# A change to a kernel

A Trainium2 kernel in raw Bass. Each change is traced through the code before it is run; then its result is given, and at the end why.

## The inputs

From the reference program:

~~~python
D_MODEL = 1024
BATCH = 1
SEQ = 1024
DEPTH = 2
DEC_BATCH = 8
DEC_SEQ = 1
PAST_LEN = 8192
PAGE_SIZE = 128
D_MIX = D_MODEL
S5_WIDTH = D_MIX // 4
S5_GROUP = 16
S5_GROUPS = S5_WIDTH // S5_GROUP
S5_STATE = 64
S5_DT_MIN = 1e-3
S5_DT_MAX = 1e-1
MLA_HEADS = 8
MLA_NOPE = 64
MLA_ROPE = 32
MLA_V = 64
MLA_WIDTH = MLA_HEADS * MLA_V
MLA_Q_LORA = D_MODEL // 4
MLA_KV_LORA = D_MODEL // 8
MLA_SCALE = (MLA_NOPE + MLA_ROPE) ** -0.5
ROPE_THETA = 10000.0
GLA_HEADS = 4
GLA_WIDTH = D_MIX - S5_WIDTH - MLA_WIDTH
GLA_DV = GLA_WIDTH // GLA_HEADS
GLA_DK = GLA_DV // 2
GLA_GATE_RANK = 16
GLA_GATE_NORM = 16.0
GLA_CHUNK = 64
D_FF = 11 * D_MODEL // 4
CONV_W = 3
QBLOCK = 128
RMS_EPS = 1e-6
NEG_INF = -1e30
IN_SPLITS = (S5_WIDTH, MLA_Q_LORA, MLA_KV_LORA, MLA_ROPE, GLA_HEADS * GLA_DK, GLA_HEADS * GLA_DK, GLA_WIDTH, GLA_GATE_RANK, GLA_WIDTH)
D_IN = sum(IN_SPLITS)
kernel_name = 'hymba_style_s5_mla_gla_convglu_step'
~~~

The reference program's inputs, by name, type and shape:

~~~text
x_prompt: float32 [1, 1024, 1024]
x_sample: float32 [8, 1, 1024]
cache_mla_ckv: float32 [2, 640, 128, 128]
cache_mla_krope: float32 [2, 640, 128, 32]
page_table: int32 [8, 64]
state_s5: float32 [2, 8, 16, 64, 2]
state_gla: float32 [2, 8, 4, 32, 64]
state_ffn_conv: float32 [2, 8, 2, 2816]
norm_mix_g: float32 [2, 1024]
w_in: float32 [2, 1024, 1456]
s5_a_re: float32 [2, 16, 64]
s5_a_im: float32 [2, 16, 64]
s5_log_dt: float32 [2, 16]
s5_b_re: float32 [2, 16, 64, 16]
s5_b_im: float32 [2, 16, 64, 16]
s5_c_re: float32 [2, 16, 16, 64]
s5_c_im: float32 [2, 16, 16, 64]
s5_d: float32 [2, 256]
s5_w_glu: float32 [2, 256, 256]
s5_b_glu: float32 [2, 256]
mla_q_norm_g: float32 [2, 256]
mla_w_qb: float32 [2, 256, 768]
mla_kv_norm_g: float32 [2, 128]
mla_w_uk: float32 [2, 128, 8, 64]
mla_w_uv: float32 [2, 128, 8, 64]
gla_w_gate: float32 [2, 16, 128]
gla_b_gate: float32 [2, 128]
gla_norm_g: float32 [2, 256]
w_out: float32 [2, 1024, 1024]
norm_ffn_g: float32 [2, 1024]
w_ffn_in: float32 [2, 1024, 5632]
ffn_conv_w: float32 [2, 3, 2816]
ffn_conv_b: float32 [2, 2816]
w_ffn_out: float32 [2, 2816, 1024]
norm_final_g: float32 [1024]
~~~

## The kernel

This version passes the check below. Parts that the changes do not touch are left out, as marked.

~~~python
import math
# ... lines 2 to 7 stand in the diff
ACT = mybir.ActivationFunctionType
AX = mybir.AxisListType.X
P = 128
D_MODEL = 1024
SEQ = 1024
DEPTH = 2
SAMPLES = 8
PAST_LEN = 8192
PAGE = 128
TOKENS = SEQ + SAMPLES
NSPLIT = 3
NCOL = TOKENS // NSPLIT
KT = D_MODEL // P
S5_GROUPS, S5_CH, S5_STATE = 16, 16, 64
S5_STEP = 8
S5_CHUNKS = SEQ // S5_STEP
HEADS, NOPE, ROPE, V_DIM, LATENT, Q_LORA = 8, 64, 32, 64, 128, 256
MLA_SCALE = (NOPE + ROPE) ** -0.5
GLA_HEADS, GLA_DK, GLA_DV, GLA_RANK, GLA_CHUNK = 4, 32, 64, 16, 64
GLA_NORM = 16.0
D_FF = 2816
FT = D_FF // P
# ... lines 30 to 37 left out
CONSTS = [("ident", P + 112), ("rope_swap", P), ("half_swap", P), ("causal", P), ("gla_mask", P),
          ("head_block", GLA_HEADS * GLA_DV), ("ones", P), ("chunk_reset", TOKENS), ("self_mask", SAMPLES),
          ("sign", 1), ("nsign", 1), ("quarter", 1)]
CONST_AT, _n = {}, 0
for _name, _w in CONSTS:
    CONST_AT[_name] = (_n, _w)
    _n += _w
CONST_COLS = _n
class Steps:
    def __init__(self, eng, sem, base=0):
        self.eng, self.sem, self.base, self.n = eng, sem, base, 0
    def link(self, ins):
        self.n += 1
        ins.then_inc(self.sem, 1)
        self.eng.wait_ge(self.sem, self.base + self.n)
V_MIX, V_FFN, V_FIN, V_CW, V_CB, V_D, V_BGLU, V_QN, V_KVN, V_BG, V_GN = 0, 8, 16, 24, 90, 112, 114, 116, 118, 119, 120
def n3(t):
    return t.rearrange("p (n j) -> p n j", n=NSPLIT)
class Trunk:
    def __init__(self, nc, I, O, scratch):
        self.nc, self.I, self.O, self.scratch = nc, I, O, scratch
# ... lines 59 to 67 stand in the diff
        self.vec = sb("vec", [P, 160])
        self.cbufT = sb("cbufT", [P, FT, 16])
        self.gtail = sb("gtail", [P, FT, 10])
        self.idx_f = sb("idx_f", [P, GROUPS, SAMPLES])
        self.idx_i = sb("idx_i", [P, GROUPS, SAMPLES], I32)
        self.idx_cur = sb("idx_cur", [P, 2, SAMPLES], I32)
        self.small = sb("small", [P, 64])
        self.ps = nc.alloc_psum_tensor("ps", [P, 8, 512], F32)
    def sb(self, name, shape, dt=F32):
        return self.nc.alloc_sbuf_tensor(name, shape, dt)
    def sem(self, name):
        s = self.nc.alloc_semaphore(name)
        self.sems.append(s)
        return s
    def end_stage(self):
        self.nc.clear_and_free_semaphores(self.sems)
        self.nc.all_engine_barrier()
        self.sems = []
    def C(self, name, w=None):
        a, n = CONST_AT[name]
        return self.cst[:, a:a + (w or n)]
    def T(self, i, n=1):
        return self.big[:, i * TOKENS:(i + n) * TOKENS]
    def W(self, a, n):
        return self.wring[:, a:a + n]
    def V(self, c, n=1):
        return self.vec[:, c:c + n]
    def psn(self, b):
        return self.ps[:, b:b + NSPLIT, 0:NCOL]
    def product(self, pe, bank, pairs):
        last = None
        for k, (lhsT, rhs) in enumerate(pairs):
# ... lines 100 to 105 stand in the diff
        s = "abcde"[:len(ap.shape) - 1]
        return ap[bass.ds(self.layer, 1)].rearrange(f"z {' '.join(s)} -> (z {s[0]}) {' '.join(s[1:])}")
    def setup(self):
        nc, I, ps, xT, big, vec, cst, idx_f = self.nc, self.I, self.ps, self.xT, self.big, self.vec, self.cst, self.idx_f
        ident = self.C("ident", P)
        z_load = self.sem("z_load")
        z_x = self.sem("z_x")
        z_tr = self.sem("z_tr")
        z_ev = self.sem("z_ev")
        z_dve = self.sem("z_dve")
        xrow = big[:, 0:QT * D_MODEL].rearrange("p (t d) -> p t d", t=QT)
        xsrow = big[0:SAMPLES, QT * D_MODEL:(QT + 1) * D_MODEL]
        pt_i = self.W(0, GROUPS * SAMPLES).bitcast(I32)
        with nc.Block() as block:
            @block.sync
            def _(sp):
                sp.dma_start(cst[:, :], I["consts"]).then_inc(z_load, 16)
                sp.dma_start(vec[:, V_FIN:V_FIN + KT], I["norm_final_g"].rearrange("(k p) -> p k", p=P)).then_inc(z_load, 16)
                sp.dma_start(xrow, I["x_prompt"].rearrange("b (t p) d -> p (b t) d", p=P)).then_inc(z_x, 16)
# ... lines 125 to 131 left out
            def _(pe):
# ... lines 133 to 135 left out
                for k in range(KT):
                    for half in range(2):
                        if n >= 4:
                            pe.wait_ge(z_ev, n - 3)
                        for t in range(4):
                            last = pe.transpose(ps[:, n % 4, t * P:(t + 1) * P],
                                                xrow[:, half * 4 + t, k * P:(k + 1) * P], ident)
                        last.then_inc(z_tr, 1)
                        n += 1
                for k in range(KT):
                    last = pe.transpose(ps[:, 4, k * 8:k * 8 + 8], xsrow[:, k * P:(k + 1) * P], ident[0:SAMPLES, 0:SAMPLES])
                last.then_inc(z_tr, 1)
            @block.scalar
            def _(act):
                n = 0
                for k in range(KT):
                    for half in range(2):
                        act.wait_ge(z_tr, n + 1)
                        act.activation(xT[:, k, half * 512:half * 512 + 512], ps[:, n % 4, :], ACT.Copy).then_inc(z_ev, 1)
                        n += 1
                act.wait_ge(z_tr, n + 1)
                act.activation(xT[:, :, SEQ:TOKENS], ps[:, 4, 0:64].rearrange("p (k b) -> p k b", b=8), ACT.Copy).then_inc(z_ev, 1)
            @block.vector
            def _(dve):
                s = Steps(dve, z_dve)
# ... lines 161 to 163 left out
                dve.tensor_scalar(idx2, idx2, float(ROWS_PAGE), self.C("quarter"), ALU.mult, ALU.add).then_inc(z_dve, 1)
    def project(self):
        nc, ps, xT, hc, rstd, wring, s5par = self.nc, self.ps, self.xT, self.hc, self.rstd, self.wring, self.s5par
        L, T, V, C = self.of_layer, self.T, self.V, self.C
# ... lines 168 to 186 left out
        cols = [sum(n for _, n, _ in parts) for _, parts in tiles]
        slot = lambda m: wring[:, (m % 4) * D_MODEL:(m % 4 + 1) * D_MODEL].rearrange("p (k c) -> p k c", k=KT)
        w_in = L("w_in").rearrange("(k p) n -> p k n", p=P)
        ones, ident = C("ones"), C("ident", P)
# ... lines 191 to 198 left out
        big = self.big
# ... lines 200 to 206 left out
        craw = tmp[:, 7 * 256:9 * 256].rearrange("p (o m q) -> p o m q", o=2, m=2)
# ... lines 208 to 210 left out
        with nc.Block() as block:
            @block.gpsimd
            def _(pool):
# ... lines 214 to 216 left out
                for name, src in par_in.items():
                    for half in range(2):
                        pool.dma_start(par(name)[half * 64:half * 64 + 64, :], src).then_inc(a_s5in, 16)
                        n += 1
                pool.dma_start(par("DT"), L("s5_log_dt").partition_broadcast(P)).then_inc(a_s5in, 16)
                b_re, b_im = (L(x).rearrange("g p c -> p g c") for x in ("s5_b_re", "s5_b_im"))
                for half, (x, y) in enumerate(((b_re, b_im), (b_im, b_re))):
                    pool.dma_start(B[half * 64:half * 64 + 64], x).then_inc(a_s5in, 16)
                    pool.dma_start(Bsw[half * 64:half * 64 + 64], y).then_inc(a_s5in, 16)
                c_re, c_im = (L(x).rearrange("g c p -> (g c) p") for x in ("s5_c_re", "s5_c_im"))
                for m in range(2):
                    for o, (x, y) in enumerate(((c_re, c_im), (c_im, c_re))):
                        pool.dma_start(craw[:, o, m, 0:64], x[m * P:(m + 1) * P]).then_inc(a_s5in, 16)
                        pool.dma_start(craw[:, o, m, 64:128], y[m * P:(m + 1) * P]).then_inc(a_s5in, 16)
                for dst, name, k in ((V_FFN, "norm_ffn_g", KT), (V_D, "s5_d", 2), (V_BGLU, "s5_b_glu", 2),
                                     (V_QN, "mla_q_norm_g", 2), (V_KVN, "mla_kv_norm_g", 1), (V_BG, "gla_b_gate", 1),
                                     (V_GN, "gla_norm_g", 2), (V_CB, "ffn_conv_b", FT)):
                    pool.dma_start(V(dst, k), L(name).rearrange("(k p) -> p k", p=P)).then_inc(a_s5in, 16)
                for i in range(3):
                    pool.dma_start(V(V_CW + FT * i, FT), L("ffn_conv_w")[i].rearrange("(k p) -> p k", p=P)).then_inc(a_s5in, 16)
            S5_IN = 16 * (5 + 4 + 8 + 8 + 3)
            @block.sync
            def _(sp):
                sp.dma_start(V(V_MIX, KT), L("norm_mix_g").rearrange("(k p) -> p k", p=P)).then_inc(a_vec, 16)
                for m, (_, parts) in enumerate(tiles):
                    if m >= 4:
                        sp.wait_ge(a_mm, m - 3)
                    for src, n, at in parts:
                        sp.dma_start(slot(m)[:, :, at:at + n], w_in[:, :, src:src + n]).then_inc(a_w[m % 4], 16)
            @block.tensor
            def _(pe):
# ... lines 248 to 254 left out
                for m, (dst, parts) in enumerate(tiles):
                    loaded[m % 4] += 16 * len(parts)
                    pe.wait_ge(a_w[m % 4], loaded[m % 4])
                    if m == 0:
                        pe.wait_ge(a_h, KT)
# ... lines 260 to 270 left out
            def _(act):
                for k in range(KT):
                    act.activation(hc[:, k, :], xT[:, k, :], ACT.Square).then_inc(a_sq, 1)
                act.wait_ge(a_var, 1)
                act.activation(rstd[:, :], rstd[:, :], ACT.Sqrt).then_inc(a_sd, 1)
# ... lines 276 to 284 left out
                for m, (dst, _) in enumerate(tiles):
                    act.wait_ge(a_mm, m + 1)
                    act.activation(n3(T(dst)[0:cols[m], :]), self.psn(3 * (m % 2))[0:cols[m]], ACT.Copy).then_inc(a_ev, 1)
# ... lines 288 to 290 left out
            def _(dve):
                s = Steps(dve, a_dve)
                dve.wait_ge(a_stat, 1)
                dve.tensor_scalar(n3(rstd[:, :]), self.psn(3), 1.0 / D_MODEL, EPS, ALU.mult, ALU.add).then_inc(a_var, 1)
# ... lines 295 to 300 left out
                TT, TS = dve.tensor_tensor, dve.tensor_scalar
                dve.wait_ge(a_s5in, S5_IN)
                dve.sem_inc(a_s5z, 1)
# ... lines 304 to 321 left out
                dve.sem_inc(a_s5z, 1)
# ... lines 323 to 369 left out
    def s5(self):
        nc, ps, hc, big = self.nc, self.ps, self.hc, self.big
        L, T, V, C, W, par = self.of_layer, self.T, self.V, self.C, self.W, self.par
        ident, half_swap = C("ident", P), C("half_swap")
# ... lines 374 to 421 left out
        with nc.Block() as block:
            @block.sync
            def _(sp):
                sp.dma_start(wglu, L("s5_w_glu").rearrange("(k p) c -> p k c", p=P)).then_inc(b_in, 16)
                sp.dma_start(hraw, L("state_s5").rearrange("b g p r -> (b g) (p r)")).then_inc(b_in, 16)
# ... lines 427 to 442 left out
                for m in range(2):
                    rows = sy[m * P:(m + 1) * P]
                    sp.dma_start(yT[:, m, 0:SEQ].rearrange("p (t k) -> p t k", t=S5_STEP), rows[:, :, SAMPLES:YW]).then_inc(b_yt, 16)
                    sp.dma_start(yT[:, m, SEQ:TOKENS], rows[:, 0, 0:SAMPLES]).then_inc(b_yt, 16)
                sp.wait_ge(b_hrow, 2)
                sp.dma_start(L("new_s5_sample").rearrange("b g p r -> (b g) (p r)"), hrow[:, 0, :]).then_inc(b_out, 16)
                sp.dma_start(L("new_s5_prompt").rearrange("b g p r -> (b g) (p r)"), hrow[0:16, 1, :]).then_inc(b_out, 16)
# ... lines 450 to 455 left out
            def _(pe):
# ... lines 457 to 465 left out
                for t in range(S5_STEP):
                    if t == 6:
                        pe.wait_ge(b_ke, 2)
                    bank = (5, 6, 7, 1)[t // 2]
                    at = 16 * (S5_STEP - 1 - t)
# ... lines 471 to 500 left out
                pe.transpose(ps[0:16, 6, P:2 * P], h1[:, 0:16], ident).then_inc(b_ht, 1)
                pe.wait_ge(b_ge, 4)
                pe.wait_ge(b_ye, 6)
                for m in range(2):
                    self.product(pe, 3 * m, [(wglu[:, k, m * P:(m + 1) * P], yT[:, k, :]) for k in range(2)]).then_inc(b_g, 1)
            @block.scalar
            def _(act):
                for m in range(2):
                    act.activation(uP[:, m, 0:SEQ].rearrange("p (s k) -> p s k", s=S5_STEP),
                                   T(m)[:, 0:SEQ].rearrange("p (k s) -> p s k", s=S5_STEP), ACT.Copy).then_inc(b_u, 1)
                    act.activation(uP[:, m, SEQ:TOKENS], T(m)[:, SEQ:TOKENS], ACT.Copy).then_inc(b_u, 1)
                act.wait_ge(b_k, 1)
                act.activation(kst, ps[:, 0, 0:256], ACT.Copy).then_inc(b_ke, 1)
                for q in range(4):
                    act.wait_ge(b_k, 2 + q)
                    act.activation(W1T[:, 4 * q:4 * q + 4, :].rearrange("p g q -> p (g q)"), ps[:, 1 + q, :], ACT.Copy).then_inc(b_ke, 1)
                for i, bank in enumerate((5, 6, 7, 1)):
                    act.wait_ge(b_k, 6 + i)
                    act.activation(Tm[:, :, 2 * i:2 * i + 2, :], ps[:, bank, :].rearrange("p (t g c) -> p g t c", t=2, g=16),
                                   ACT.Copy).then_inc(b_ke, 1)
# ... lines 521 to 523 left out
                act.activation(hd[:, 1, 0:64], hraw.rearrange("p (q r) -> p r q", r=2)[:, 1, :], ACT.Copy).then_inc(b_hd, 1)
# ... lines 525 to 542 left out
            def _(dve):
                s = Steps(dve, b_dve)
                STT, TT = dve.scalar_tensor_tensor, dve.tensor_tensor
# ... lines 546 to 595 left out
    def gla(self):
        nc, ps, hc, big = self.nc, self.ps, self.hc, self.big
        L, T, V, C, W = self.of_layer, self.T, self.V, self.C, self.W
        ident, gmask, hblock = C("ident", P), C("gla_mask"), C("head_block")
# ... lines 600 to 627 left out
        at = [0]
# ... lines 629 to 639 left out
        st = take(8)
# ... lines 641 to 646 left out
        with nc.Block() as block:
# ... lines 648 to 779 left out
            def _(dve):
                s = Steps(dve, c_dve)
                TT, TS, STT = dve.tensor_tensor, dve.tensor_scalar, dve.scalar_tensor_tensor
# ... lines 783 to 851 left out
    def mla_keys(self):
        nc, ps, rstd, big = self.nc, self.ps, self.rstd, self.big
        L, T, V, C, W = self.of_layer, self.T, self.V, self.C, self.W
        ident, ones, swap = C("ident", P), C("ones"), C("rope_swap")
# ... lines 856 to 870 left out
        with nc.Block() as block:
# ... lines 872 to 929 left out
            def _(dve):
                TT, TS, STT = dve.tensor_tensor, dve.tensor_scalar, dve.scalar_tensor_tensor
# ... lines 932 to 948 left out
    def mla_prompt(self):
        nc, ps, hc = self.nc, self.ps, self.hc
        L, T, V, C, W = self.of_layer, self.T, self.V, self.C, self.W
        ident, swap, causal = C("ident", P), C("rope_swap"), C("causal")
# ... lines 953 to 980 left out
        st = W(1152, 16)
# ... lines 982 to 990 left out
        with nc.Block() as block:
# ... lines 992 to 1013 left out
            def _(pe):
                pe.sem_inc(e_mm, PRODUCTS)
                with pe.Fori(0, TURNS) as i:
                    pe.wait_ge(e_wq, i * 112 + 112)
                    pe.wait_ge(e_cat, i + 1)
                    pe.transpose(ps[:, 6, 0:P], wuk, ident).then_inc(e_mm, 1)
                    self.product(pe, 0, [(wqn[:, k, :], T(9 + k)) for k in range(2)]).then_inc(e_mm, 1)
                    self.product(pe, 3, [(wqr[:, k, :], T(9 + k)) for k in range(2)]).then_inc(e_mm, 1)
                    pe.wait_ge(e_ev, i * 4 + 2)
                    self.product(pe, 0, [(swap, qraw)]).then_inc(e_mm, 1)
                    pe.wait_ge(e_uk, i + 1)
                    self.product(pe, 3, [(wukT[:, 0, :], qn)]).then_inc(e_mm, 1)
                    pe.wait_ge(e_rot, i + 1)
                    self.product(pe, 0, [(wukT[:, 1, :], qn)]).then_inc(e_mm, 1)
# ... lines 1028 to 1039 left out
                    def transposes(u):
                        z, q = units[u]
                        pe.wait_ge(e_pn, i * NU + (u + 1))
                        for g in range(banks_of[u]):
                            at = first_bank[u] + g
                            if at >= 2:
                                pe.wait_ge(e_te, i * NBK + (at - 1))
# ... lines 1047 to 1072 left out
            def _(act):
                with act.Fori(0, TURNS) as i:
                    for n, (dst, bank) in enumerate(((qn, 0), (qraw, 3), (qlat[0], 3), (qlat[1], 0))):
                        act.wait_ge(e_mm, (i + 1) * PRODUCTS + (2, 3, 5, 6)[n])
                        act.activation(n3(dst), self.psn(bank), ACT.Copy).then_inc(e_ev, 1)
                    def exponentials(u):
# ... lines 1079 to 1083 left out
                        act.activation(prob[u % 2][:, 0:n], ps[:, 2 * (u % 2):2 * (u % 2) + 2, :].rearrange("p b n -> p (b n)")[:, 0:n],
                                       ACT.Exp, bias=st[:, u % 2:u % 2 + 1], scale=MLA_SCALE,
                                       accum_out=st[:, 2 + u % 2:3 + u % 2]).then_inc(e_p, 1)
                    def output(u):
                        z, q = units[u]
                        act.wait_ge(e_o, i * NU + (u + 1))
                        act.activation(olat[z][:, q * P:(q + 1) * P], ps[:, 6 + u % 2, 0:P], ACT.Copy).then_inc(e_oe, 1)
# ... lines 1091 to 1097 left out
            def _(dve):
                TT, TS = dve.tensor_tensor, dve.tensor_scalar
                dve.memset(wukT, 0.0).then_inc(e_cat, 1)
                dve.wait_ge(e_cat, 1)
                with dve.Fori(0, TURNS) as i:
# ... lines 1103 to 1110 left out
                    TT(qrot, qrot, tmp, ALU.add).then_inc(e_rot, 1)
# ... lines 1112 to 1117 left out
                    def maxima(u):
# ... lines 1119 to 1121 left out
                        two = ps[:, 2 * (u % 2):2 * (u % 2) + 2, :].rearrange("p b n -> p (b n)")
# ... lines 1123 to 1126 left out
                        TS(st[:, u % 2:u % 2 + 1], st[:, 6 + u % 2:7 + u % 2], -MLA_SCALE, None, ALU.mult).then_inc(e_nb, 1)
                    def reciprocals(u):
# ... lines 1129 to 1131 left out
                        dve.reciprocal(st[:, 4 + u % 2:5 + u % 2], st[:, 2 + u % 2:3 + u % 2]).then_inc(e_r, 1)
                    def copies(u):
                        z, q = units[u]
                        for g in range(banks_of[u]):
                            at = first_bank[u] + g
                            w = (min(4 * g + 4, q + 1) - 4 * g) * P
                            dve.wait_ge(e_t, i * NBK + (at + 1))
                            if u >= 2:
                                dve.wait_ge(e_o, i * NU + (u - 1))
                            dve.tensor_copy(pT[u % 2][:, 4 * g * P:4 * g * P + w], ps[:, 4 + at % 2, 0:w]).then_inc(e_te, 1)
# ... lines 1142 to 1157 left out
    def mla_sample(self):
        nc, ps, hc, big = self.nc, self.ps, self.hc, self.big
        L, T, V, C, W = self.of_layer, self.T, self.V, self.C, self.W
        ident = C("ident", P)
# ... lines 1162 to 1182 left out
        at = [0]
# ... lines 1184 to 1200 left out
        st = take(16)[0:64]
# ... lines 1202 to 1211 left out
        with nc.Block() as block:
            @block.sync
            def _(sp):
                sp.dma_start(wuv, L("mla_w_uv").rearrange("l h n -> l (h n)")).then_inc(f_wuv, 16)
            @block.gpsimd
            def _(pool):
# ... lines 1218 to 1220 left out
                def gather(g, slot, first):
                    if not first:
                        pool.wait_ge(f_sc, g)
                    pool.tensor_copy(self.idx_cur[:, slot, :].unsqueeze(1), self.idx_i[:, bass.ds(g, 1), :]).then_inc(f_idx, 1)
                    pool.wait_ge(f_idx, g + 2)
                    for b in range(SAMPLES):
# ... lines 1227 to 1230 left out
                        at = bass.IndirectOffsetOnAxis(self.idx_cur[:, slot, b:b + 1].bitcast(U32), 0)
                        pool.indirect_dma_start(KB[slot][b], None, ckv_rows, at).then_inc(f_k[slot][b], 16)
                        pool.indirect_dma_start(RB[slot][b], None, krope_rows, at).then_inc(f_k[slot][b], 16)
# ... lines 1234 to 1242 left out
            def _(pe):
                x = ps[0:64, 4, 0:SAMPLES]
                pe.matmul(x, W(1024, 64), self.ckv_s, start=True, stop=False)
                pe.matmul(x, W(1088, 64)[0:ROPE], self.kpe_s, start=False, stop=True).then_inc(f_self, 1)
                pe.wait_ge(f_sd, 3)
                pe.transpose(ps[0:8, 6, 0:64], px, ident[0:64, 0:64]).then_inc(f_self, 1)
# ... lines 1249 to 1279 left out
                def values(g, slot):
                    made, free = pe.to_reg(g + 3), pe.to_reg(g + 1)
                    pe.wait_ge(f_q, 2)
                    pe.wait_ge(f_p, made)
                    pe.wait_ge(f_pte, free)
# ... lines 1285 to 1304 left out
                pe.transpose(ps[:, 6, 0:64], out, ident[0:64, 0:64]).then_inc(f_self, 1)
# ... lines 1306 to 1311 left out
            def _(act):
                act.sem_inc(f_kte, 2)
                act.wait_ge(f_sd, 2)
                act.activation(px, px, ACT.Exp, bias=nm[1], scale=MLA_SCALE, accum_out=lsum).then_inc(f_sd, 1)
                def keys(g):
                    for b in range(SAMPLES):
                        act.wait_ge(f_kt, 8 * g + (b + 1))
                        act.wait_ge(f_s, 8 * g + (b + 1))
                        act.activation(ktb[b % 2], ps[:, b % 2, :], ACT.Copy).then_inc(f_kte, 1)
# ... lines 1321 to 1331 left out
                act.activation(oT, ps[:, 6, 0:64], ACT.Copy).then_inc(f_end, 1)
            @block.vector
            def _(dve):
                TT, TS, STT = dve.tensor_tensor, dve.tensor_scalar, dve.scalar_tensor_tensor
                for sem, n in ((f_rte, 2), (f_s, 2), (f_sc, 1), (f_p, 2), (f_pt, 2), (f_pte, 1), (f_pv, 8), (f_oc, 1)):
                    dve.sem_inc(sem, n)
# ... lines 1338 to 1341 left out
                TS(m[1], mx, MLA_SCALE, None, ALU.mult).then_inc(f_sd, 1)
                TS(nm[1], mx, -MLA_SCALE, None, ALU.mult).then_inc(f_sd, 1)
# ... lines 1344 to 1358 left out
                def maxima(g, slot, s):
                    dve.wait_ge(f_sc, g + 2)
                    s.link(dve.reduce_max(mx, ps[0:64, 4 + slot, :], AX))
                    s.link(TS(m[slot], mx, MLA_SCALE, m[1 - slot], ALU.mult, ALU.max))
                    TS(nm[slot], m[slot], -1.0, None, ALU.mult).then_inc(f_nm, 1)
# ... lines 1364 to 1368 left out
                def sums(g, slot, s):
                    dve.wait_ge(f_p, g + 3)
                    s.link(STT(lsum, lsum, alpha[slot], rs[slot], ALU.mult, ALU.add))
                def update(g, slot):
                    dve.wait_ge(f_pv, 8 * g + 16)
                    STT(out, out, alpha[slot], ps[0:64, 7, 0:P], ALU.mult, ALU.add).then_inc(f_oc, 1)
# ... lines 1375 to 1381 left out
                s = Steps(dve, f_dve, 2)
# ... lines 1383 to 1386 left out
                with dve.Fori(0, GR // 2 - 1) as i:
                    s = Steps(dve, f_dve, i * 6 + FIRST)
                    group(2 * i + 1, 1, s)
                    group(2 * i + 2, 0, s)
                assert s.n == 6
                s = Steps(dve, f_dve, FIRST + 6 * (GR // 2 - 1))
# ... lines 1393 to 1396 left out
                TS(out, out, lsum, None, ALU.mult).then_inc(f_end, 1)
                dve.wait_ge(f_self, 5)
                v = ps[:, 5, 0:64].rearrange("p (t z b) -> p t z b", z=2, b=8)
                for z in range(2):
                    rows = slice(64 * z, 64 * z + 64)
                    dve.tensor_copy(hc[rows, 2:6, SEQ:TOKENS], v[rows, :, z, :])
    def project_out(self):
        nc, xT, hc = self.nc, self.xT, self.hc
# ... lines 1405 to 1407 left out
        w_out = self.of_layer("w_out").rearrange("(k p) n -> p k n", p=P)
        slot = lambda m: self.W(m * D_MODEL, D_MODEL).rearrange("p (k c) -> p k c", k=KT)
        with nc.Block() as block:
            @block.sync
            def _(sp):
                with sp.Fori(0, KT // 4) as i:
                    for m in range(4):
                        sp.wait_ge(o_mm, i * 4 + (m + 1))
                        sp.dma_start(slot(m), w_out[:, :, bass.ds(i * 512 + m * P, P)]).then_inc(o_w[m], 16)
            @block.tensor
            def _(pe):
                pe.sem_inc(o_mm, 4)
                with pe.Fori(0, KT // 4) as i:
                    for m in range(4):
                        pe.wait_ge(o_w[m], i * 16 + 16)
                        pe.wait_ge(o_ev, i * 4 + (m + 1))
                        self.product(pe, 3 * (m % 2), [(slot(m)[:, k, :], hc[:, k, :]) for k in range(KT)]).then_inc(o_mm, 1)
            @block.vector
            def _(dve):
                dve.sem_inc(o_ev, 2)
                with dve.Fori(0, KT // 4) as i:
                    for m in range(4):
                        dve.wait_ge(o_mm, i * 4 + (m + 5))
# ... lines 1431 to 1493 stand in the diff
                sp.wait_ge(g_out, 48)
            @block.gpsimd
            def _(pool):
                for x in g:
                    last = pool.memset(x[:, 0:2], 0.0)
                last.then_inc(g_ce, 1)
            @block.tensor
            def _(pe):
                pe.wait_ge(g_in, 16)
                for f in range(FT):
                    last = pe.transpose(ps[:, 6, f * 16:f * 16 + 16], craw[:, f * P:(f + 1) * P], ident[0:16, 0:16])
                last.then_inc(g_ct, 1)
# ... lines 1506 to 1546 stand in the diff
                    act.activation(crow[:, 4 * q * P:4 * q * P + w], ps[0:10, 6 + q % 2, 0:w], ACT.Copy).then_inc(g_te, 1)
# ... lines 1548 to 1590 stand in the diff
        ident, ones = C("ident", P), C("ones")
        h_sq, h_st, h_var, h_sd, h_h = (self.sem(n) for n in ("h_sq", "h_st", "h_var", "h_sd", "h_h"))
        h_tr, h_ev, h_out, h_dve = (self.sem(n) for n in ("h_tr", "h_ev", "h_out", "h_dve"))
        y = big[:, 0:QT * D_MODEL].rearrange("p (t d) -> p t d", t=QT)
        ysm = big[0:SAMPLES, QT * D_MODEL:(QT + 1) * D_MODEL]
        with nc.Block() as block:
            @block.tensor
            def _(pe):
                for k in range(KT):
                    pe.wait_ge(h_sq, k + 1)
                    for n in range(NSPLIT):
                        last = pe.matmul(ps[:, 3 + n, 0:NCOL], ones, hc[:, k, n * NCOL:(n + 1) * NCOL],
                                         start=(k == 0), stop=(k == KT - 1))
                last.then_inc(h_st, 1)
                pe.wait_ge(h_h, KT)
                n = 0
                for t in range(QT + 1):
                    w = P if t < QT else SAMPLES
                    for half in range(2):
                        if n >= 2:
                            pe.wait_ge(h_ev, n - 1)
                        for k in range(4):
                            last = pe.transpose(ps[0:w, n % 2, k * P:(k + 1) * P], hc[:, 4 * half + k, t * P:t * P + w], ident)
# ... lines 1614 to 1616 left out
            def _(act):
                for k in range(KT):
                    act.activation(hc[:, k, :], xT[:, k, :], ACT.Square).then_inc(h_sq, 1)
                act.wait_ge(h_var, 1)
                act.activation(rstd[:, :], rstd[:, :], ACT.Sqrt).then_inc(h_sd, 1)
                n = 0
                for t in range(QT + 1):
                    for half in range(2):
                        act.wait_ge(h_tr, n + 1)
                        dst = y[:, t, half * 512:(half + 1) * 512] if t < QT else ysm[:, half * 512:(half + 1) * 512]
                        act.activation(dst, ps[0:P if t < QT else SAMPLES, n % 2, :], ACT.Copy).then_inc(h_ev, 1)
                        n += 1
            @block.vector
            def _(dve):
                s = Steps(dve, h_dve)
                dve.wait_ge(h_st, 1)
                dve.tensor_scalar(n3(rstd[:, :]), self.psn(3), 1.0 / D_MODEL, EPS, ALU.mult, ALU.add).then_inc(h_var, 1)
                dve.wait_ge(h_sd, 1)
                s.link(dve.reciprocal(rstd[:, :], rstd[:, :]))
                for k in range(KT):
                    dve.scalar_tensor_tensor(hc[:, k, :], xT[:, k, :], V(V_FIN + k), rstd[:, :], ALU.mult, ALU.mult).then_inc(h_h, 1)
# ... lines 1638 to 1646 left out
OUTPUTS = {
    "y_prompt": (1, SEQ, D_MODEL), "y_sample": (SAMPLES, 1, D_MODEL),
    "new_ckv_prompt": (DEPTH, 1, QT, PAGE, LATENT), "new_krope_prompt": (DEPTH, 1, QT, PAGE, ROPE),
    "new_s5_prompt": (DEPTH, 1, S5_GROUPS, S5_STATE, 2), "new_gla_prompt": (DEPTH, 1, GLA_HEADS, GLA_DK, GLA_DV),
    "new_conv_prompt": (DEPTH, 1, 2, D_FF), "new_ckv_sample": (DEPTH, SAMPLES, 1, LATENT),
    "new_krope_sample": (DEPTH, SAMPLES, 1, ROPE), "new_s5_sample": (DEPTH, SAMPLES, S5_GROUPS, S5_STATE, 2),
    "new_gla_sample": (DEPTH, SAMPLES, GLA_HEADS, GLA_DK, GLA_DV), "new_conv_sample": (DEPTH, SAMPLES, 2, D_FF),
}
def trunk(nc, I, O, scratch):
# ... lines 1656 to 1658 left out
    with nc.Fori(0, DEPTH) as layer:
# ... lines 1660 to 1664 left out
def shape_constants():
# ... lines 1666 to 1668 left out
    c["ident"][r, r] = 1
# ... lines 1670 to 1680 left out
    half = ROPE // 2
# ... lines 1682 to 1687 left out
def kernel(**inputs):
# ... lines 1689 to 1694 left out
    I = {n: nc.dram_tensor(f"in_{n}", a.shape, mybir.dt.from_np(a.dtype), kind="ExternalInput").ap() for n, a in arrays.items()}
# ... lines 1696 to 1703 left out
~~~

## The check

Each version is built for the chip and then run in the instruction-level simulator with its race detector on. The run must end, and the outputs must be finite and agree with the reference within bounds. A version can fail by a data race, a semaphore race, a deadlock, NaN or inf, wrong values, a read of memory that it has not written, or a refusal by the build. The simulator fills memory that was never written with NaN and refuses most reads of bytes that still belong to an earlier tile. The race detector takes semaphore waits and drains, with what follows from them, as order. Queue order serves between TensorE's matmuls and transposes, except in the row-tile case below; on another engine it does not order a compute instruction's write after an earlier compute instruction's read, whatever the distance. It also counts as data races, when nothing orders them, two engines on one PSUM bank and 32-partition quadrant, reads included; two matmuls from different row tiles of one tiling mode into one bank and quadrant; and two Pool instructions in which different Q7 cores both read or both write the same 16 partitions, the cores being counted from each operand's start partition. A wait on an engine's compute instruction covers its earlier compute instructions. Most reads of SBUF or PSUM bytes last written under another tensor's name are refused, padding included.

## Change 1, to the kernel above

~~~diff
--- before.py
+++ after.py
@@ -2,6 +2,7 @@
 import concourse.bass as bass
 from concourse import mybir
 F32 = mybir.dt.float32
+F32R = mybir.dt.float32r
 I32 = mybir.dt.int32
 U32 = mybir.dt.uint32
 ALU = mybir.AluOpType
@@ -59,9 +60,24 @@
         self.sems = []
         sb = self.sb
         self.xT = sb("xT", [P, KT, TOKENS])
+        base = (nc.sbuf_base + 31) // 32 * 32
         self.hc = sb("hc", [P, KT, TOKENS])
         self.big = sb("big", [P, FT * TOKENS])
         self.wring = sb("wring", [P, 3 * D_FF])
+        at = lambda name, shape, word, dt=F32R: nc.alloc_sbuf_tensor_at(name, shape, dt, offset=base + 4 * word)
+        two = lambda name, shape, words: [at(f"{name}{i}", shape, w) for i, w in enumerate(words)]
+        hidden = 3 * KT * TOKENS
+        self.streamH = at("streamH", [P, KT, TOKENS], KT * TOKENS)
+        self.streamL = at("streamL", [P, KT, TOKENS], 2 * KT * TOKENS)
+        self.stream_raw = at("stream_raw", [P, KT, TOKENS], hidden, F32)
+        self.hidH = two("hidH", [P, 2, TOKENS], (hidden, hidden + 4 * TOKENS))
+        self.hidL = two("hidL", [P, 2, TOKENS], (hidden + 2 * TOKENS, hidden + 6 * TOKENS))
+        tail = hidden + KT * TOKENS
+        self.upH = two("upH", [P, KT, P], (6176, tail))
+        self.upL = two("upL", [P, KT, P], (6176 + D_MODEL, tail + D_MODEL))
+        self.downH = two("downH", [P, D_MODEL], (tail + 2 * D_MODEL, tail + 4 * D_MODEL))
+        self.downL = two("downL", [P, D_MODEL], (tail + 3 * D_MODEL, tail + 5 * D_MODEL))
+        assert tail + 6 * D_MODEL <= KT * TOKENS + FT * TOKENS + 3 * D_FF
         self.cst = sb("cst", [P, CONST_COLS])
         self.rstd = sb("rstd", [P, TOKENS])
         self.s5par = sb("s5par", [P, 40, S5_GROUPS])
@@ -100,6 +116,16 @@
             for n in range(NSPLIT):
                 last = pe.matmul(self.ps[0:lhsT.shape[1], bank + n, 0:NCOL], lhsT, rhs[:, n * NCOL:(n + 1) * NCOL],
                                  start=(k == 0), stop=(k == len(pairs) - 1))
+        return last
+    def split_product(self, pe, bank, terms, ready=None):
+        last = None
+        for k, (wh, wl, xh, xl) in enumerate(terms):
+            if ready:
+                ready(k)
+            for i, (w, x) in enumerate(((wh, xh), (wl, xh), (wh, xl))):
+                for n in range(NSPLIT):
+                    last = pe.matmul(self.ps[:, bank + n, 0:NCOL], w, x[:, n * NCOL:(n + 1) * NCOL],
+                                     start=(k == 0 and i == 0), stop=(k == len(terms) - 1 and i == 2))
         return last
     def of_layer(self, name):
         ap = self.I[name] if name in self.I else self.O[name]
@@ -1431,63 +1457,89 @@
                         x = xT[:, bass.ds(i * 4 + m, 1), :].rearrange("p o n -> p (o n)")
                         dve.tensor_tensor(n3(x), n3(x), self.psn(3 * (m % 2)), ALU.add).then_inc(o_ev, 1)
     def ffn(self):
-        nc, ps, xT, hc, big, rstd = self.nc, self.ps, self.xT, self.hc, self.big, self.rstd
-        L, T, V, C, W, vec = self.of_layer, self.T, self.V, self.C, self.W, self.vec
+        nc, ps, xT, hc, rstd = self.nc, self.ps, self.xT, self.hc, self.rstd
+        L, V, C, vec = self.of_layer, self.V, self.C, self.vec
         ident, ones = C("ident", P), C("ones")
         g_sq = self.sem("g_sq")
         g_st = self.sem("g_st")
         g_var = self.sem("g_var")
         g_sd = self.sem("g_sd")
+        g_n = self.sem("g_n")
         g_h = self.sem("g_h")
+        g_hl = self.sem("g_hl")
         g_in = self.sem("g_in")
         g_ct = self.sem("g_ct")
         g_ce = self.sem("g_ce")
         g_w = [self.sem(f"g_w{i}") for i in range(2)]
-        g_gate = self.sem("g_gate")
-        g_val = self.sem("g_val")
+        g_wh = [self.sem(f"g_wh{i}") for i in range(2)]
+        g_ws = [self.sem(f"g_ws{i}") for i in range(2)]
+        g_wo = self.sem("g_wo")
+        g_dh = self.sem("g_dh")
+        g_ds = self.sem("g_ds")
+        g_up = [self.sem(f"g_up{i}") for i in range(2)]
         g_gc = self.sem("g_gc")
         g_vc = self.sem("g_vc")
         g_conv = self.sem("g_conv")
         g_gelu = self.sem("g_gelu")
-        g_act = self.sem("g_act")
+        g_ah = self.sem("g_ah")
+        g_al = self.sem("g_al")
+        g_mm = self.sem("g_mm")
+        g_ev = self.sem("g_ev")
         g_tt = self.sem("g_tt")
         g_te = self.sem("g_te")
-        g_wo = [self.sem(f"g_wo{i}") for i in range(2)]
-        g_mm = self.sem("g_mm")
-        g_ev = self.sem("g_ev")
         g_out = self.sem("g_out")
         g_dve = self.sem("g_dve")
-        wslot = [W(i * 2 * D_MODEL, 2 * D_MODEL).rearrange("p (k c) -> p k c", k=KT) for i in range(2)]
-        base = 4 * D_MODEL
-        g = [W(base + i * (TOKENS + 2), TOKENS + 2) for i in range(2)]
-        c = [W(base + 2 * (TOKENS + 2) + i * TOKENS, TOKENS) for i in range(2)]
-        wo = [W(i * D_FF, D_FF).rearrange("p (k c) -> p k c", k=FT) for i in range(2)]
+        work = hc[:, :, :].rearrange("p m n -> p (m n)")
+        raw = [work[:, i * D_MODEL:(i + 1) * D_MODEL].rearrange("p (k c) -> p k c", k=KT) for i in range(2)]
+        raw_down = work[:, 2 * D_MODEL:3 * D_MODEL]
+        g = [work[:, 3 * D_MODEL + i * (TOKENS + 2):3 * D_MODEL + (i + 1) * (TOKENS + 2)] for i in range(2)]
+        c = work[:, 3 * D_MODEL + 2 * (TOKENS + 2):3 * D_MODEL + 2 * (TOKENS + 2) + TOKENS]
         cp = self.small[:, 0:8].rearrange("p (s i) -> p s i", s=2)
-        craw = big[0:16, 0:D_FF]
-        act_all = big[:, :].rearrange("p (f n) -> p f n", f=FT)
-        crow = hc[0:10, 0:3, :].rearrange("p m n -> p (m n)")[:, 0:D_FF]
+        craw, crow = self.big[0:16, 0:D_FF], self.big[0:10, 0:D_FF]
+        normed, sH, sL, upH, upL, downH, downL = (self.stream_raw, self.streamH, self.streamL,
+                                                  self.upH, self.upL, self.downH, self.downL)
         w_up = L("w_ffn_in").rearrange("(k p) n -> p k n", p=P)
         w_down = L("w_ffn_out").rearrange("(k p) n -> p k n", p=P)
         cbuf = self.cbufT[:, :, :].rearrange("p f (b i) -> p f b i", b=SAMPLES)
         cpar = vec[:, V_CW:V_CW + 4 * FT].rearrange("p (i f) -> p f i", i=4)
         TT_BANKS = (FT + 3) // 4
         LINKS = 4
+        PAIRS = FT // 2
+        def last_pair(i):
+            return isinstance(i, int) and i == PAIRS - 1
+        def down_parts(i):
+            if not last_pair(i):
+                return [[x[:, :] for x in part] for part in (downH, downL)]
+            return [[x[:, :, :].rearrange("p k c -> p (k c)") for x in part] for part in (upH, upL)]
+        def pipeline(eng, up, down):
+            up(0, 0)
+            with eng.Fori(0, (PAIRS - 3) // 2) as j:
+                for s in range(2):
+                    up(2 * j + (s + 1), (s + 1) % 2)
+                    down(2 * j + s, s)
+            for i in range(PAIRS - 2, PAIRS):
+                up(i, i % 2)
+                down(i - 1, (i - 1) % 2)
+            down(PAIRS - 1, (PAIRS - 1) % 2)
         with nc.Block() as block:
             @block.sync
             def _(sp):
                 sp.dma_start(craw, L("state_ffn_conv").rearrange("b i f -> (b i) f")).then_inc(g_in, 16)
+                def up_weights(f):
+                    for u in range(2):
+                        sp.wait_ge(g_ws[u], f + 1)
+                        sp.dma_start(raw[u], w_up[:, :, bass.ds(f * P + u * D_FF, P)]).then_inc(g_w[u], 16)
+                def down_weights(f):
+                    sp.wait_ge(g_ds, f + 1)
+                    sp.dma_start(raw_down.unsqueeze(1), w_down[:, bass.ds(f, 1), :]).then_inc(g_wo, 16)
+                for f in range(2):
+                    up_weights(f)
+                with sp.Fori(0, FT - 2) as f:
+                    down_weights(f)
+                    up_weights(f + 2)
+                for f in range(FT - 2, FT):
+                    down_weights(f)
                 sp.dma_start(L("new_conv_sample")[:, 0, :], L("state_ffn_conv")[:, 1, :]).then_inc(g_out, 16)
-                with sp.Fori(0, FT // 2) as i:
-                    for s in range(2):
-                        sp.wait_ge(g_val, i * 2 + (s + 1))
-                        for half in range(2):
-                            sp.dma_start(wslot[s][:, :, half * P:(half + 1) * P],
-                                         w_up[:, :, bass.ds(i * (2 * P) + (half * D_FF + s * P), P)]).then_inc(g_w[s], 16)
-                sp.wait_ge(g_act, FT)
-                with sp.Fori(0, KT // 2) as i:
-                    for s in range(2):
-                        sp.wait_ge(g_mm, i * 2 + (s + 1))
-                        sp.dma_start(wo[s], w_down[:, :, bass.ds(i * (2 * P) + s * P, P)]).then_inc(g_wo[s], 16)
                 sp.wait_ge(g_te, TT_BANKS)
                 sp.dma_start(L("new_conv_prompt").rearrange("b i f -> (b i) f"), crow[0:2]).then_inc(g_out, 16)
                 sp.dma_start(L("new_conv_sample")[:, 1, :], crow[2:10]).then_inc(g_out, 16)
@@ -1506,41 +1558,87 @@
                 for k in range(KT):
                     pe.wait_ge(g_sq, k + 1)
                     for n in range(NSPLIT):
-                        last = pe.matmul(ps[:, 3 + n, 0:NCOL], ones, hc[:, k, n * NCOL:(n + 1) * NCOL],
+                        last = pe.matmul(ps[:, 3 + n, 0:NCOL], ones, normed[:, k, n * NCOL:(n + 1) * NCOL],
                                          start=(k == 0), stop=(k == KT - 1))
                 last.then_inc(g_st, 1)
-                pe.wait_ge(g_h, KT)
-                with pe.Fori(0, FT // 2) as i:
-                    for s in range(2):
-                        pe.wait_ge(g_w[s], i * 32 + 32)
-                        pe.wait_ge(g_gc, i * 2 + (s + 1))
-                        self.product(pe, 3, [(wslot[s][:, k, P:2 * P], hc[:, k, :]) for k in range(KT)]).then_inc(g_gate, 1)
-                        pe.wait_ge(g_vc, i * 2 + (s + 1))
-                        self.product(pe, 0, [(wslot[s][:, k, 0:P], hc[:, k, :]) for k in range(KT)]).then_inc(g_val, 1)
-                pe.wait_ge(g_act, FT)
-                for q in range(TT_BANKS):
-                    if q >= 2:
-                        pe.wait_ge(g_te, q - 1)
-                    for f in range(4 * q, min(4 * q + 4, FT)):
-                        last = pe.transpose(ps[0:10, 6 + q % 2, (f % 4) * P:(f % 4 + 1) * P], self.gtail[:, f, :], ident)
-                    last.then_inc(g_tt, 1)
-                with pe.Fori(0, KT // 2) as i:
-                    for s in range(2):
-                        pe.wait_ge(g_wo[s], i * 16 + 16)
-                        pe.wait_ge(g_ev, i * 2 + (s + 1))
-                        self.product(pe, 3 * s, [(wo[s][:, k, :], act_all[:, k, :]) for k in range(FT)]).then_inc(g_mm, 1)
+                def stream_ready(k):
+                    pe.wait_ge(g_hl, k + 1)
+                def up(i, parity):
+                    for t in range(2):
+                        f = 2 * i + t
+                        for u, (bank, free) in enumerate(((3, g_gc), (0, g_vc))):
+                            pe.wait_ge(g_ws[u], f + 2)
+                            pe.wait_ge(free, f + 1)
+                            if t == 0 and not (isinstance(i, int) and i == 0):
+                                pe.wait_ge(g_ev, 8 * i + (u - 1))
+                            self.split_product(pe, bank, [(upH[u][:, k, :], upL[u][:, k, :], sH[:, k, :], sL[:, k, :])
+                                                          for k in range(KT)],
+                                               stream_ready if isinstance(i, int) and f == 0 and u == 0 else None).then_inc(g_up[u], 1)
+                def down(i, parity):
+                    gone = 2 * i + 4 if not last_pair(i) else FT
+                    dH, dL = down_parts(i)
+                    pe.wait_ge(g_ds, 2 * i + 3)
+                    pe.wait_ge(g_al, 2 * i + 2)
+                    aH, aL = self.hidH[parity], self.hidL[parity]
+                    for n in range(KT):
+                        if n == 0:
+                            pe.wait_ge(g_gc, gone + 1)
+                        if n == 1:
+                            pe.wait_ge(g_vc, gone + 1)
+                        pe.wait_ge(g_ev, 8 * i + (n + 7))
+                        cols = slice(n * P, (n + 1) * P)
+                        self.split_product(pe, 3 * ((n + 1) % 2), [(dH[t][:, cols], dL[t][:, cols], aH[:, t, :], aL[:, t, :])
+                                                                   for t in range(2)]).then_inc(g_mm, 1)
+                def up_last(i, parity):
+                    up(i, parity)
+                    if last_pair(i):
+                        for q in range(TT_BANKS):
+                            pe.wait_ge(g_gc, FT + 1)
+                            if q >= 2:
+                                pe.wait_ge(g_te, q - 1)
+                            for f in range(4 * q, min(4 * q + 4, FT)):
+                                last = pe.transpose(ps[0:10, 6 + q % 2, (f % 4) * P:(f % 4 + 1) * P], self.gtail[:, f, :], ident)
+                            last.then_inc(g_tt, 1)
+                pipeline(pe, up_last, down)
             @block.scalar
             def _(act):
                 for k in range(KT):
-                    act.activation(hc[:, k, :], xT[:, k, :], ACT.Square).then_inc(g_sq, 1)
+                    act.activation(normed[:, k, :], xT[:, k, :], ACT.Square).then_inc(g_sq, 1)
+                def up_split(u, f):
+                    act.wait_ge(g_w[u], f * 16 + 16)
+                    act.activation(upH[u][:, :, :], raw[u], ACT.Copy).then_inc(g_wh[u], 1)
+                up_split(0, 0)
+                up_split(1, 0)
                 act.wait_ge(g_ct, 1)
                 act.activation(self.cbufT[:, :, :].rearrange("p f i -> p (f i)"), ps[:, 6, 0:FT * 16], ACT.Copy).then_inc(g_ce, 1)
                 act.wait_ge(g_var, 1)
                 act.activation(rstd[:, :], rstd[:, :], ACT.Sqrt).then_inc(g_sd, 1)
-                with act.Fori(0, FT // 2) as i:
-                    for s in range(2):
-                        act.wait_ge(g_conv, i * 2 + (s + 1))
-                        act.activation(c[s], c[s], ACT.Gelu_apprx_tanh).then_inc(g_gelu, 1)
+                for k in range(KT):
+                    act.wait_ge(g_n, k + 1)
+                    act.activation(sH[:, k, :], normed[:, k, :], ACT.Copy).then_inc(g_h, 1)
+                def up(i, parity):
+                    for t in range(2):
+                        f = 2 * i + t
+                        last = last_pair(i) and t == 1
+                        act.wait_ge(g_up[0], f + 1)
+                        if not last:
+                            up_split(0, f + 1)
+                        act.wait_ge(g_conv, f + 1)
+                        act.activation(c, c, ACT.Gelu_apprx_tanh).then_inc(g_gelu, 1)
+                        act.wait_ge(g_up[1], f + 1)
+                        if not last:
+                            up_split(1, f + 1)
+                        act.wait_ge(g_vc, f + 2)
+                        act.activation(self.hidH[parity][:, t, :], c, ACT.Copy).then_inc(g_ah, 1)
+                        if not (isinstance(i, int) and i == 0):
+                            down_split(i - 1, t)
+                    if last_pair(i):
+                        for t in range(2):
+                            down_split(i, t)
+                def down_split(i, t):
+                    act.wait_ge(g_wo, i * 32 + (16 * t + 16))
+                    act.activation(down_parts(i)[0][t], raw_down, ACT.Copy).then_inc(g_dh, 1)
+                pipeline(act, up, lambda i, parity: None)
                 for q in range(TT_BANKS):
                     act.wait_ge(g_tt, q + 1)
                     w = min(4, FT - 4 * q) * P
@@ -1548,43 +1646,67 @@
             @block.vector
             def _(dve):
                 TT, TS, STT = dve.tensor_tensor, dve.tensor_scalar, dve.scalar_tensor_tensor
-                for x, n in ((g_val, 2), (g_gc, 1), (g_vc, 1), (g_mm, 2), (g_ev, 2)):
+                for x, n in ((g_ws[0], 1), (g_ws[1], 1), (g_ds, 1), (g_gc, 1), (g_vc, 1), (g_ev, 8)):
                     dve.sem_inc(x, n)
+                def up_split(u, f):
+                    dve.wait_ge(g_wh[u], f + 1)
+                    TT(upL[u][:, :, :], raw[u], upH[u][:, :, :], ALU.subtract).then_inc(g_ws[u], 1)
+                up_split(0, 0)
+                up_split(1, 0)
                 dve.wait_ge(g_st, 1)
                 TS(n3(rstd[:, :]), self.psn(3), 1.0 / D_MODEL, EPS, ALU.mult, ALU.add).then_inc(g_var, 1)
                 dve.wait_ge(g_sd, 1)
                 s0 = Steps(dve, g_dve)
                 s0.link(dve.reciprocal(rstd[:, :], rstd[:, :]))
+                def stream_low(k):
+                    dve.wait_ge(g_h, k + 1)
+                    TT(sL[:, k, :], normed[:, k, :], sH[:, k, :], ALU.subtract).then_inc(g_hl, 1)
                 for k in range(KT):
-                    STT(hc[:, k, :], xT[:, k, :], V(V_FFN + k), rstd[:, :], ALU.mult, ALU.mult).then_inc(g_h, 1)
+                    STT(normed[:, k, :], xT[:, k, :], V(V_FFN + k), rstd[:, :], ALU.mult, ALU.mult).then_inc(g_n, 1)
+                    if k:
+                        stream_low(k - 1)
+                stream_low(KT - 1)
                 dve.wait_ge(g_ce, 2)
-                with dve.Fori(0, FT // 2) as i:
-                    for s in range(2):
-                        f = 2 * i + s
-                        st = Steps(dve, g_dve, i * (2 * LINKS) + (1 + LINKS * s))
-                        dve.tensor_copy(cp[:, s, :].unsqueeze(1), cpar[:, bass.ds(f, 1), :])
-                        dve.wait_ge(g_gate, f + 1)
-                        dve.tensor_copy(n3(g[s][:, 2:]), self.psn(3)).then_inc(g_gc, 1)
+                def up(i, parity):
+                    for t in range(2):
+                        f = 2 * i + t
+                        last = last_pair(i) and t == 1
+                        st = Steps(dve, g_dve, f * LINKS + 1)
+                        dve.tensor_copy(cp[:, t, :].unsqueeze(1), cpar[:, bass.ds(f, 1), :])
+                        dve.wait_ge(g_up[0], f + 1)
+                        dve.tensor_copy(n3(g[t][:, 2:]), self.psn(3)).then_inc(g_gc, 1)
                         dve.wait_ge(g_gc, f + 2)
-                        w = [cp[:, s, j:j + 1] for j in range(4)]
-                        dve.tensor_copy(self.gtail[:, bass.ds(f, 1), :], g[s][:, SEQ:TOKENS + 2].unsqueeze(1))
-                        st.link(TS(c[s], g[s][:, 2:], w[2], w[3], ALU.mult, ALU.add))
-                        st.link(STT(c[s][:, 0:SEQ], g[s][:, 1:SEQ + 1], w[1], c[s][:, 0:SEQ], ALU.mult, ALU.add))
-                        cs = c[s][:, SEQ:TOKENS].unsqueeze(1)
+                        w = [cp[:, t, j:j + 1] for j in range(4)]
+                        dve.tensor_copy(self.gtail[:, bass.ds(f, 1), :], g[t][:, SEQ:TOKENS + 2].unsqueeze(1))
+                        st.link(TS(c, g[t][:, 2:], w[2], w[3], ALU.mult, ALU.add))
+                        st.link(STT(c[:, 0:SEQ], g[t][:, 1:SEQ + 1], w[1], c[:, 0:SEQ], ALU.mult, ALU.add))
+                        cs = c[:, SEQ:TOKENS].unsqueeze(1)
                         st.link(STT(cs, cbuf[:, bass.ds(f, 1), :, 1], w[1], cs, ALU.mult, ALU.add))
-                        st.link(STT(c[s][:, 0:SEQ], g[s][:, 0:SEQ], w[0], c[s][:, 0:SEQ], ALU.mult, ALU.add))
+                        st.link(STT(c[:, 0:SEQ], g[t][:, 0:SEQ], w[0], c[:, 0:SEQ], ALU.mult, ALU.add))
                         STT(cs, cbuf[:, bass.ds(f, 1), :, 0], w[0], cs, ALU.mult, ALU.add).then_inc(g_conv, 1)
-                        dve.wait_ge(g_val, f + 3)
-                        h = act_all[:, bass.ds(f, 1), :].rearrange("p o n -> p (o n)")
+                        if not last:
+                            up_split(0, f + 1)
+                        dve.wait_ge(g_up[1], f + 1)
                         dve.wait_ge(g_gelu, f + 1)
-                        TT(n3(h), self.psn(0), n3(c[s]), ALU.mult).then_inc(g_vc, 1)
-                dve.wait_ge(g_vc, FT + 1)
-                dve.sem_inc(g_act, FT)
-                with dve.Fori(0, KT // 2) as i:
-                    for s in range(2):
-                        dve.wait_ge(g_mm, i * 2 + (s + 3))
-                        x = xT[:, bass.ds(i * 2 + s, 1), :].rearrange("p o n -> p (o n)")
-                        TT(n3(x), n3(x), self.psn(3 * s), ALU.add).then_inc(g_ev, 1)
+                        TT(n3(c), self.psn(0), n3(c), ALU.mult).then_inc(g_vc, 1)
+                        if not last:
+                            up_split(1, f + 1)
+                        dve.wait_ge(g_ah, f + 1)
+                        TT(self.hidL[parity][:, t, :], c, self.hidH[parity][:, t, :], ALU.subtract).then_inc(g_al, 1)
+                        if not (isinstance(i, int) and i == 0):
+                            down_split(i - 1, t)
+                    if last_pair(i):
+                        for t in range(2):
+                            down_split(i, t)
+                def down_split(i, t):
+                    dH, dL = down_parts(i)
+                    dve.wait_ge(g_dh, 2 * i + (t + 1))
+                    TT(dL[t], raw_down, dH[t], ALU.subtract).then_inc(g_ds, 1)
+                def down(i, parity):
+                    for n in range(KT):
+                        dve.wait_ge(g_mm, 8 * i + (n + 1))
+                        TT(n3(xT[:, n, :]), n3(xT[:, n, :]), self.psn(3 * ((n + 1) % 2)), ALU.add).then_inc(g_ev, 1)
+                pipeline(dve, up, down)
     def final(self):
         nc, ps, xT, hc, big, rstd = self.nc, self.ps, self.xT, self.hc, self.big, self.rstd
         C, V = self.C, self.V
~~~

### Trace

1. Hunks in order.
   - The first adds the `F32R` name.
   - The next places `streamH/L`, `stream_raw`, `hidH/L`, `upH/L` and `downH/L` by offset over `hc`, `big` and `wring`.
   - `split_product` is new: three matmul passes per term, into three banks.
   - The `ffn` header has new semaphores `g_n, g_hl, g_wh, g_ws, g_wo, g_dh, g_ds, g_up, g_ah, g_al`. The work buffers `raw`, `raw_down`, `g`, `c` move into `hc`, and `craw`/`crow` into `big`.
   - A `pipeline` helper drives pairs of hidden tiles.
   - The SP queue gets interleaved `up_weights`/`down_weights` loads.
   - PE gets `up`, `down`, `up_last`. ACT and DVE get the splits, the convolution and the residual adds.

2. Layout in fp32 words from `base`. `hc` takes 0..8256, `big` 8256..30960, `wring` 30960..39408. `streamH` is 8256..16512, `streamL` 16512..24768, `stream_raw` 24768..33024; the four hid tensors of 2064 words exactly tile `stream_raw`. `tail` = 33024; the last down tensor ends at 39168, below 39408. In `hc`, `raw` is 0..2048, `raw_down` 2048..3072, `g` 3072..5140, `c` 5140..6172, `upH[0]` 6176..7200, `upL[0]` 7200..8224. No overlap among these inside `hc`.

3. Does `streamH` collide with `craw`, both at word 8256? ACT writes `sH` only after `act.wait_ge(g_ct, 1)`, and `g_ct` is on the last transpose that reads `craw`. `crow` is written by ACT after `g_tt`, which PE raises after its last up product, so the `sH` reads are finished. Both are written and read under the name `big`. Closed.

4. Stream preparation. ACT squares into `normed`, PE sums into banks 3 to 5, DVE reads them after `g_st`. The STT that overwrites `normed` follows `g_st` and `g_sd`. ACT copies `sH` after `g_n`, DVE subtracts after `g_h`, and PE's first product waits on `g_hl` per k. That also places bank 3's first reuse after the DVE statistics read.

5. Bank reuse between up and down. `g_ev` starts at 8. Before `up(i)` the downs through i-2 have run, so the total is 8i; the last bank-3 add (n=6) makes 8i-1 and the last bank-0 add (n=7) makes 8i. The waits `8 * i + (u - 1)` are exactly these. In `down`, n needs the add of n-2: 8 + 8i + n - 1 = 8i+n+7, as written. The up readers are covered by `gone + 1` = 2i+5 (for the last pair `FT` + 1) on `g_gc` and `g_vc`. Consistent.

6. Buffer `c` over one tile: the DVE taps raise `g_conv`, ACT applies gelu and raises `g_gelu`, DVE multiplies and raises `g_vc`, ACT copies to `hidH` after `g_vc` f+2, and DVE subtracts after `g_ah` f+1. The next tile's first write of `c` comes after `dve.wait_ge(g_gc, f + 2)`, on a later DVE instruction than that subtract, which covers the read. No race there.

7. Are the weight halves the right ones? Before, bank 3 (gate, into `g`) used `wslot[..., P:2 * P]`, loaded with `half * D_FF` at half=1, so columns from D_FF. Now `up_weights` loads `raw[u]` from `f * P + u * D_FF`, and PE's pairing `((3, g_gc), (0, g_vc))` gives bank 3 to u=0, so columns from 0. DVE still copies bank 3 into `g` and convolves it. The gate and value are exchanged. This gives finite wrong values if the run gets to the end.

8. Now the SP queue, by hand. `g_ws[0]`, `g_ws[1]` and `g_ds` each start at 1.
   - `up_weights(0)` needs g_ws 1: goes; g_w = 16.
   - `up_weights(1)` needs g_ws 2, given by `up_split(u, 0)` on DVE before the statistics: goes; g_w = 32.
   - Loop f=0: `down_weights(0)` needs g_ds 1: goes; g_wo = 16. `up_weights(2)` needs g_ws 3, given by `up_split(u, 1)` during tile 0: goes; g_w = 48.
   - Loop f=1: `down_weights(1)` needs `g_ds` 2. Only after it does `up_weights(3)` stand in the queue.

9. Who raises `g_ds` to 2? Only DVE's `down_split`, first called as `down_split(i - 1, t)` with i=1, t=0, that is at the end of tile f=2. The prologue `up(0, 0)` skips it, since i is the int 0.

10. DVE at tile f=2: it copies the gate after `g_up[0]` 3, finishes the taps, and then, `last` being false, runs `up_split(0, 3)`: `dve.wait_ge(g_wh[0], 4)`. ACT gives that count in its own `up_split(0, 3)`, which begins with `act.wait_ge(g_w[0], 3 * 16 + 16)` = 64. Step 8 has `g_w[0]` at 48; the sixteen missing come from `up_weights(3)`.

11. Does tile 2 otherwise get this far? PE `up(1)` t=0 needs `g_ws[0]` 4 = 1 + three splits (0, 1, 2). The split of tile 2 occurs in tile 1 from `g_w` 48, which arrives. `g_gc` 3 and `g_ev` 7 are met, so `g_up[0]` reaches 3. ACT then stands on `g_w[0]` 64, DVE on `g_wh[0]` 4, SP on `g_ds` 2. Could ACT's `down_split(0, 0)` run earlier by another path? It is after `up_split(0, 3)` and `up_split(1, 3)` in the same body, and queues do not skip. The circle is SP → DVE → ACT → SP, independent of timing.

12. Remaining places, briefly. `down_split(i-1, t)` overwrites `downH` after `g_up[0]` of pair i, which follows PE's `down(i-2)`. The last pair's down weights reuse `upH/upL` after `g_up[1]` = 22. `raw_down.unsqueeze(1)` is [128,1,1024] against [128,1,1024]. PE's low and high operands are all F32R, written so by ACT and DVE. Nothing here is met before tile 2.

13. Weighing: the exchanged halves of step 7 would show only in a finished output. The circular wait of steps 8 to 11 is certain in the first layer at the third hidden tile, and no data race was found ahead of it. The forecast is a run that stops with SP, ACT and DVE waiting on each other.

Verdict before the run: it deadlocks (chance of passing: 2 in 100).

### Result

The version deadlocked.

~~~text
DeadlockException: Deadlock detected!
simulate(): machine quiescent with 8 timeline(s) still parked — deadlock:
  Core 0: ACT waits for SP, SP waits for DVE, DVE waits for ACT.
  The program has branches, so an instruction said to be still to come may never run.
  Core 0: ACT is stuck at I-8233 (Activation, kernel.py:1609): g_w0 (Sem110) is 48 and must be >= 64. SP I-5625 (DMACopy, kernel.py:1531) adds 16 on each pass of its loop, and SP is stuck in that loop at I-9321; 2 more instructions would add to it.
  Core 0: SP is stuck at I-9321 (FusedRegOps, just before kernel.py:1534): g_ds (Sem118) is 1 and must be >= 2. DVE I-8383 (EventSemaphore) adds 1 on each pass of its loop, and DVE is stuck in that loop at I-8531; 10 more instructions would add to it.
  Core 0: DVE is stuck at I-8531 (TensorTensor, kernel.py:1653): g_wh0 (Sem112) is 3 and must be >= 4. ACT I-8171 (Activation, kernel.py:1609) adds 1 on each pass of its loop, and ACT is stuck in that loop at I-8233; 9 more instructions would add to it.
  Core 0: PE is stuck at I-6247 (EventSemaphore, just before kernel.py:127): g_ws0 (Sem114) is 4 and must be >= 5. DVE I-8381 (EventSemaphore) adds 1 on each pass of its loop, and DVE is stuck in that loop at I-8531; 10 more instructions would add to it.
  Core 0: PL is stuck at I-8968 (EventSemaphore, just before kernel.py:99): barrier_Pool_Activation_PE_DVE_SP_gather (Sem96) is 0 and must be >= 4. SP I-1238 (Drain, j
~~~

## Trying a fix

Steps 8 to 11 hold: `g_w0` 48 below 64 is ACT's line, `g_ds` 1 below 2 SP's, `g_wh0` 3 below 4 DVE's. SP must issue `up_weights(3)` before `down_weights(1)`, matching ACT's order. Step 7's exchanged halves need `(1 - u) * D_FF`.

~~~diff
--- before.py
+++ after.py
@@ -1529,14 +1529,14 @@
                     for u in range(2):
                         sp.wait_ge(g_ws[u], f + 1)
-                        sp.dma_start(raw[u], w_up[:, :, bass.ds(f * P + u * D_FF, P)]).then_inc(g_w[u], 16)
+                        sp.dma_start(raw[u], w_up[:, :, bass.ds(f * P + (1 - u) * D_FF, P)]).then_inc(g_w[u], 16)
                 def down_weights(f):
                     sp.wait_ge(g_ds, f + 1)
                     sp.dma_start(raw_down.unsqueeze(1), w_down[:, bass.ds(f, 1), :]).then_inc(g_wo, 16)
-                for f in range(2):
+                for f in range(3):
                     up_weights(f)
-                with sp.Fori(0, FT - 2) as f:
+                with sp.Fori(0, FT - 3) as f:
                     down_weights(f)
-                    up_weights(f + 2)
-                for f in range(FT - 2, FT):
+                    up_weights(f + 3)
+                for f in range(FT - 3, FT):
                     down_weights(f)
                 sp.dma_start(L("new_conv_sample")[:, 0, :], L("state_ffn_conv")[:, 1, :]).then_inc(g_out, 16)
~~~

Tile f consumes up weights f+1, then down weights f-2, a lead of three that SP now follows. The loop issues up loads 3 to 21, the tail down loads 19 to 21, so every load still occurs once; each raw buffer keeps its `g_ws` or `g_ds` guard. Bank 3 again receives columns from `D_FF`. The unreached later pairs, the last pair's borrowed buffers and F32R accuracy could hide another fault, but their counts agree, so passing is likely. Chance of passing: 82 in 100.

The patched version passed the check.

The run confirms that both edits together complete with values within bounds; the patched version was not run on a chip, and neither edit was tested alone. The patch cures the fault by reordering SP's loads, keeping the split products and single `raw_down`. "SP must issue" is too strong: putting `down_split` ahead of `up_split(0, f + 1)` in both ACT and DVE would break this circle too.

## Why change 1 failed

The deciding rule comes from the code: a queue stops at its wait, so a load behind that wait cannot start until the count is met, whatever the other buffers hold. Before the change no `w_up` load stood behind a wait of the `w_down` stream, because all `w_down` loads stood after `sp.wait_ge(g_act, FT)`. For the second fault, bank 3 feeds the convolution and so needs the columns from `D_FF`. A chip would hang too, since the Trainium skill's page on debugging hangs names unsatisfiable semaphore waits as a cause.

The trace in hindsight. The forecast was right. Steps 8 to 11 decided it, and they hold. Step 1 slips in its inventory: `craw` already lay in `big` before the change, so only `crow` moved there, and `g_wo` is not a new name but a pair of semaphores made into one.

Step 11 names the three engines of the circle. The message also shows PE waiting for tile 3, which confirms that it had passed tile 2's waits.

Step 7's second fault, gate and value columns exchanged, is real in the code: the old kernel fed bank 3 from columns at `D_FF`. The patched version removes it with `(1 - u) * D_FF`. Its wrong values were never shown by a run, because the deadlock came first. Step 12's last sentence is wrong: `down_weights(0)` fills `raw_down` before tile 2, as step 8 has it, and PE reads F32R operands from tile 0 on. The verdict does not rest on it. The first run went through the lines of step 4 and, for its first tiles, of step 6; it reached no product of `down`, no `down_split` and no write of `crow`. The patched version ran through those lines too, and the check reported no race.

To carry over. For each wait in a queue that issues loads, find the point at which the consuming engines give the count, and check that no load they need before that point stands behind the wait in the same queue.
